# A change to a kernel

A Trainium2 kernel in Tile. Each change is traced through the code before it is run; then its result is given, and at the end why.

## The inputs

From the reference program:

~~~python
D_MODEL = 1024
BATCH = 1
SEQ = 2048
DEPTH = 1
DEC_BATCH = 8
DEC_SEQ = 1
PAST_LEN = 16384
PAGE_SIZE = 128
EPS = 1e-6
D_LRU = D_MODEL
LRU_BLOCKS = 8
LRU_BW = D_LRU // LRU_BLOCKS
LRU_C = 8.0
CONV_W = 4
GLA_HEADS = 4
GLA_DV = D_MODEL // GLA_HEADS
GLA_DK = GLA_DV // 2
GLA_RANK = 16
GLA_TAU = 16.0
GLA_CHUNK = 64
D_GLA = GLA_HEADS * GLA_DV
D_MIX = D_LRU + D_GLA
IN_SIZES = (D_LRU, D_LRU, GLA_HEADS * GLA_DK, GLA_HEADS * GLA_DK, D_GLA, GLA_RANK, D_GLA)
D_IN = sum(IN_SIZES)
SPLITS = [int(s) for s in np.cumsum(IN_SIZES)[:-1]]
kernel_name = "hymba_rglru_gla_adaln_step"
_drawn_inputs = setup_inputs
def setup_inputs(seed: int = 0) -> dict:
    key = jax.random.key(seed)
    ks = jax.random.split(key, 24)
    nrm = lambda k, s, sc: jax.random.normal(k, s, jnp.float32) * sc
    u = jax.random.uniform(ks[14], (DEPTH, D_LRU), jnp.float32, 0.9, 0.999)
    s = u ** (1.0 / LRU_C)
    lru_lambda = jnp.log(s) - jnp.log1p(-s)
    return {
        "x_prompt": nrm(ks[0], (BATCH, SEQ, D_MODEL), 1.0),
        "x_sample": nrm(ks[1], (DEC_BATCH, DEC_SEQ, D_MODEL), 1.0),
        "state_lru_h": nrm(ks[2], (DEPTH, DEC_BATCH, D_LRU), 0.5),
        "state_lru_conv": nrm(ks[3], (DEPTH, DEC_BATCH, CONV_W - 1, D_LRU), 1.0),
        "state_gla": nrm(ks[4], (DEPTH, DEC_BATCH, GLA_HEADS, GLA_DK, GLA_DV), 1.0),
        "c_prompt": nrm(ks[5], (BATCH, D_MODEL), 1.0),
        "c_sample": nrm(ks[6], (DEC_BATCH, D_MODEL), 1.0),
        "g_norm": 1.0 + nrm(ks[7], (DEPTH, D_MODEL), 0.02),
        "w_ada": nrm(ks[8], (DEPTH, D_MODEL, 3 * D_MODEL), 0.5 * D_MODEL ** -0.5),
        "b_ada": nrm(ks[9], (DEPTH, 3 * D_MODEL), 0.02),
        "w_in": nrm(ks[10], (DEPTH, D_MODEL, D_IN), D_MODEL ** -0.5),
        "conv_w": nrm(ks[11], (DEPTH, CONV_W, D_LRU), CONV_W ** -0.5),
        "conv_b": nrm(ks[12], (DEPTH, D_LRU), 0.02),
        "w_gate_x": nrm(ks[13], (DEPTH, LRU_BLOCKS, LRU_BW, LRU_BW), LRU_BW ** -0.5),
        "b_gate_x": nrm(ks[15], (DEPTH, D_LRU), 0.02),
        "w_gate_a": nrm(ks[16], (DEPTH, LRU_BLOCKS, LRU_BW, LRU_BW), LRU_BW ** -0.5),
        "b_gate_a": nrm(ks[17], (DEPTH, D_LRU), 0.02),
        "lru_lambda": lru_lambda,
        "w_gla_g2": nrm(ks[18], (DEPTH, GLA_RANK, GLA_HEADS * GLA_DK), GLA_RANK ** -0.5),
        "b_gla_g2": nrm(ks[19], (DEPTH, GLA_HEADS * GLA_DK), 0.02),
        "g_gla_norm": 1.0 + nrm(ks[20], (DEPTH, GLA_HEADS, GLA_DV), 0.02),
        "w_out": nrm(ks[21], (DEPTH, D_MIX, D_MODEL), D_MIX ** -0.5),
        "g_final": 1.0 + nrm(ks[22], (D_MODEL,), 0.02),
    }
def setup_inputs(seed=0):
    import zlib
    import numpy as np
    out = dict(_drawn_inputs(seed))
    spreads = {}
    factors = {'b_gate_x': 8.0, 'b_gate_a': 8.0, 'b_gla_g2': 5.926, 'g_gla_norm': 8.0, 'g_final': 2.796}
    for name, (base, spread) in spreads.items():
        noise = np.random.default_rng([zlib.crc32(name.encode()), seed]).standard_normal(out[name].shape)
        drawn = base * np.exp(spread * noise) if base else spread * noise
        out[name] = __import__('jax').numpy.asarray(drawn.astype(out[name].dtype))
    for name, factor in factors.items():
        out[name] = (out[name] * factor).astype(out[name].dtype)
    return out
~~~

## The kernel

This version passes the check below. Parts that the changes do not touch are left out, as marked.

~~~python
# ... lines 1 to 5 stand in the diff
from concourse._compat import with_exitstack
F32 = mybir.dt.float32
F32R = mybir.dt.float32r
I32 = mybir.dt.int32
AF = mybir.ActivationFunctionType
OP = mybir.AluOpType
P = 128
D = 1024
KT = D // P
T = 2048
TH = T // 2
NS = 8
H = 4
DK = 128
DV = 256
# ... lines 21 to 28 stand in the diff
SEGS = (((0, 512), (512, 512)), ((0, 384), (384, 384), (768, 264)))
HEADS = (3, 0, 1, 2)
LRU_TILES = ((0,), (1, 2), (3, 4), (5, 6, 7))
def dram(ap, off, pattern):
    return bass.AP(tensor=ap.tensor, offset=ap.offset + off, ap=pattern)
@with_exitstack
def hybrid_kernel(ctx, tc, i, o):
    nc = tc.nc
    V, S, G, PE, SP = nc.vector, nc.scalar, nc.gpsimd, nc.tensor, nc.sync
    const = ctx.enter_context(tc.tile_pool(name="const", bufs=1))
    dpool = ctx.enter_context(tc.tile_pool(name="dpool", bufs=1, space=bass.MemoryType.DRAM))
    psum = ctx.enter_context(tc.tile_pool(name="psum", bufs=1, space=bass.MemoryType.PSUM))
    def acc():
        return psum.tile([P, 512], F32, tag="acc", name="acc", bufs=4)
    def tps():
        return psum.tile([P, 512], F32, tag="tp", name="tp", bufs=2)
# ... lines 45 to 47 left out
    ident = const.tile([P, P], F32, name="ident")
    p1 = ExitStack()
    cp = p1.enter_context(tc.tile_pool(name="cp", bufs=1))
    hnp = p1.enter_context(tc.tile_pool(name="hnp", bufs=1))
    wp = p1.enter_context(tc.tile_pool(name="wp", bufs=2))
    xp = p1.enter_context(tc.tile_pool(name="xp", bufs=2))
    xp.tile([P, PAD_XP], F32, name="pad", bufs=1)
    jp = xp.tile([P, 512], I32, tag="f512", name="jp")[:, :P]
    G.iota(jp, pattern=[[1, P]], base=0, channel_multiplier=-1)
    V.tensor_scalar(ident, jp, 0.0, None, op0=OP.is_equal)
# ... lines 58 to 72 left out
    vecT = cp.tile([P, KT, NROW], F32, name="vecT")
    sc = cp.tile([P, KT, 32], F32, tag="sc", name="sc")
    V.memset(sc, 0.0)
    Gm = cp.tile([P, KT, 9], F32, name="Gm")
    Sh = cp.tile([P, KT, 9], F32, name="Sh")
    gsc = cp.tile([P, KT], F32, name="gsc")
    hbx = cp.tile([P, KT], F32, name="hbx")
    hba = cp.tile([P, KT], F32, name="hba")
    lc2 = cp.tile([P, KT], F32, name="lc2")
    lc4 = cp.tile([P, KT], F32, name="lc4")
    St = [cp.tile([P, DV], F32, name=f"S{h}") for h in range(H)]
# ... lines 84 to 89 stand in the diff
        x = pool.tile([P, 16], F32, tag="rs_x", name="rs_x", bufs=1)[:rows, :n]
        V.tensor_scalar(x, ss, scale, EPS, op0=OP.mult, op1=OP.add)
        V.tensor_scalar(t.bitcast(I32), x.bitcast(I32), 1, None, op0=OP.logical_shift_right)
        V.tensor_scalar(y.bitcast(I32), t.bitcast(I32), -1, 0x5F3759DF, op0=OP.mult, op1=OP.add)
        for it in range(3):
            V.tensor_tensor(t, y, y, op=OP.mult)
            V.scalar_tensor_tensor(t, t, -0.5, x, op0=OP.mult, op1=OP.mult)
            V.scalar_tensor_tensor(out if it == 2 else y, t, 1.5, y, op0=OP.add, op1=OP.mult)
    gls = hnp.tile([48, TH + NS], F32R, name="gls")
    hnp.tile([P, PAD], F32, name="pad")
    hh = hnp.tile([P, KT, TH + 64], F32R, name="hh")
    hl = hnp.tile([P, KT, TH + 64], F32R, name="hl")
# ... lines 102 to 116 stand in the diff
            pt = tps().rearrange("p (k t) -> p k t", k=2)
            f = xp.tile([P, 2, 256], F32, tag="f512", name="hnf")
            for kt in range(2):
                for j in range(2):
                    PE.transpose(pt[:, kt, j * P:(j + 1) * P],
                                 xt[j][:, (k2 + kt) * P:(k2 + kt + 1) * P], ident)
            S.activation(f[:, 0], pt[:, 0], AF.Identity, scale=Gm[:, k2, 8:9], bias=Sh[:, k2, 8:9])
# ... lines 124 to 129 stand in the diff
            q = 2 * g + j
            if q in (0, 1, 7):
                x = xp.tile([P, TH + NS], F32, tag="xt", name="xt")[:, :D]
            elif q == 2:
                x = gp.tile([P, D], F32, tag="on", name="xo")
            else:
                x = gp.tile([P, D], F32, tag="vh" if q < 5 else "vl", name="xv", bufs=2)
            t0 = TH + q * P
            SP.dma_start(x, i["x_prompt"][0, t0:t0 + P])
            xt.append(x)
        normalize(xp, xt)
        return xt
    fs = cp.tile([P, KT, NS], F32, name="fs")
    def modulate_samples(pool, xn):
        pt = tps()[:, :64].rearrange("p (k b) -> p k b", b=NS)
        for kt in range(KT):
            PE.transpose(pt[:, kt], xn[:NS, kt * P:(kt + 1) * P], ident[:NS, :NS])
        V.tensor_tensor(fs, pt, Gm[:, :, :NS], op=OP.mult)
        V.tensor_tensor(fs, fs, Sh[:, :, :NS], op=OP.add)
    def hn_sample():
        c = slice(TH, TH + NS)
# ... lines 151 to 174 stand in the diff
    def value_mm(ps, c, w, n, kts):
        for kt in range(*kts):
            hi, lo, _ = w[kt // 4]
            PE.matmul(ps, hh[:, kt, c], hi[:, kt % 4], start=kt == 0, stop=False)
# ... lines 179 to 272 stand in the diff
        la = st.tile([P, KT], F32, name="la")
        lb = st.tile([P, KT], F32, name="lb")
        S.activation(la, vecT[:, :, R_LAM], AF.Abs)
        S.activation(la, la, AF.Exp, scale=-1.0)
        S.activation(la, la, AF.Ln, bias=1.0)
        V.tensor_scalar(lb, vecT[:, :, R_LAM], 0.0, None, op0=OP.min)
# ... lines 279 to 285 stand in the diff
        V.tensor_tensor(ml[:, 0:1], ml[:, 0:1], ml[:, 1:2], op=OP.mult)
        V.tensor_scalar(ml[:, 1:2], ml[:, 0:1], -1.0, 1.0, op0=OP.mult, op1=OP.add)
        V.tensor_copy(g2h, g2r)
# ... lines 289 to 309 stand in the diff
            a, b = hh[:, kt, c0:c0 + n], hl[:, kt, c0:c0 + n]
# ... lines 311 to 317 stand in the diff
        (G if half == 1 and ct in LRU_TILES[3][1:] else S).dma_start(
            mixd[t0:t0 + npr // P, :, ct].rearrange("t p c -> p t c"),
            y[:, :npr].rearrange("p (t c) -> p t c", c=P))
        if npr < n:
            V.tensor_copy(mixs[:, ct, :NS], y[:, npr:n])
    pend = []
    clock = [0, 0]
    def after(units, fn, gla=False):
        clock[1] += 1
        heapq.heappush(pend, (clock[0] + units, clock[1], fn, gla))
    def tick(units=1.0):
# ... lines 329 to 335 left out
        while any(e[3] for e in pend):
# ... lines 337 to 340 left out
    def ada_gate():
        pg = acc()
        def step(kt):
            w = xp.tile([P, TH + NS], F32, tag="xt", name="xt")[:, :D]
            SP.dma_start(w, i["w_ada"][0, kt * P:(kt + 1) * P, 2 * D:])
            def mm():
                for g in range(4):
                    PE.matmul(pg[32 * g:32 * g + 32, :256], sc[:, kt], w[:, g * 256:(g + 1) * 256],
                              start=kt == 0, stop=kt == KT - 1)
                if kt + 2 < KT:
                    step(kt + 2)
                if kt == KT - 1:
                    gr = xp.tile([P, 512], F32, tag="f512", name="gr")[:, :256]
                    S.copy(gr, pg[:, :256])
                    SP.dma_start(gated, gr)
# ... lines 356 to 373 stand in the diff
        vs = gp.tile([P, DV], F32, tag="os", name="vs")
        ps = acc()
        for kt in range(KT):
            raw = w[kt // 4][2]
            for g in range(4):
                PE.matmul(ps[32 * g:32 * g + NS, :n4], fs[:, kt], raw[:, kt % 4, g * n4:(g + 1) * n4],
                          start=kt == 0, stop=kt == KT - 1)
        for g in range(4):
            r = slice(32 * g, 32 * g + NS)
            (S.copy if g % 2 else V.tensor_copy)(vs[r, :min(n4, DV - g * n4)], ps[r, :min(n4, DV - g * n4)])
        for g in range(4):
            c = slice(g * n4, min((g + 1) * n4, DV))
# ... lines 386 to 411 stand in the diff
        ps = acc()
        PE.matmul(ps[:, :n], g2s[:, h * DK:(h + 1) * DK], gls[:, c0:c0 + n], start=True, stop=True)
        ps = ps[:, :n]
        b2 = vecT[:, h, R_BG2:R_BG2 + 1]
        xb = gp.tile([P, 512], F32, tag="xb", name="xb", bufs=3)[:, :n]
        e = gp.tile([P, 512], F32, tag="e", name="e", bufs=2)[:, :n]
        S.activation(e, ps, AF.Abs, bias=b2)
        V.tensor_scalar(xb, ps, b2, 0.0, op0=OP.add, op1=OP.min)
        S.activation(e, e, AF.Exp, scale=-1.0)
# ... lines 421 to 431 stand in the diff
            S.activation(smp[:, 2], b[:, npr:n], AF.Exp, scale=1.0 / 16)
        b3 = b[:, :npr].rearrange("p (c t) -> p c t", t=P)
        for c in range(nch):
            V.tensor_tensor_scan(b3[:, c], b3[:, c], b3[:, c], 0.0, op0=OP.add, op1=OP.bypass)
        f = gp.tile([P, 8], F32, tag="f", name="f", bufs=3)
        V.tensor_copy(f[:, 0:1], b3[:, 0, 63:64])
        V.tensor_tensor(f[:, 1:1 + nch], b3[:, :, 127], b3[:, :, 63], op=OP.subtract)
        if nch > 1:
            V.tensor_tensor(f[:, 1:nch], f[:, 1:nch], b3[:, 1:, 63], op=OP.add)
        mid = gp.tile([P, 4], F32, tag="mid", name="mid")
        V.tensor_copy(mid[:, :nch], b3[:, :, 63])
        S.activation(f[:, :1 + nch], f[:, :1 + nch], AF.Exp, scale=1.0 / 16)
        V.tensor_tensor(b3, b3, mid[:, :nch, None].to_broadcast([P, nch, P]), op=OP.subtract)
        e2 = gp.tile([P, 512], F32, tag="e", name="e", bufs=2)
# ... lines 446 to 461 stand in the diff
        return e1, e2, f, smp
    def gla_start(half, h, s, prep):
        qi, ki, f, _ = prep
        c0, n = SEGS[half][s]
        nch = min(n, TH - c0) // P
        first = half == 0 and s == 0
        pa = tps()
        pk = tps()
        for c in range(nch):
            t = slice(c * P, (c + 1) * P)
# ... lines 472 to 479 left out
        kT = [xp.tile([P, 512], F32R, tag="f512", name="kTh"), gp.tile([P, 512], F32R, tag="kTl", name="kTl")]
        S.copy(kT[0][:, :nch * P], pk[:, :nch * P])
        V.tensor_tensor(kT[1][:, :nch * P], pk[:, :nch * P], kT[0][:, :nch * P].bitcast(F32), op=OP.subtract)
        on = gp.tile([P, 4, DV], F32, tag="on", name="on")
        ss = gp.tile([P, 4], F32, tag="oss", name="oss")
# ... lines 485 to 487 left out
    def gla_chunk(half, h, s, c, prep, run, v):
        qi, _, f, _ = prep
        kT, on, ss = run
        first = half == 0 and s == 0 and c == 0
        t = slice(c * P, (c + 1) * P)
        pkv = psum.tile([P, 512], F32, tag="kv", name="pkv", bufs=1)[:, :DV]
        tt = SEGS[half][s][0] // P + c
        vh, vl = [x[tt // 4][:, tt % 4] for x in v]
# ... lines 496 to 498 left out
        po = psum.tile([P, 512], F32, tag="o", name="po", bufs=1)[:, :DV]
# ... lines 500 to 510 left out
    def gla_norm(nch, run):
        _, on, ss = run
        rs = gp.tile([P, 4], F32, tag="ors", name="ors")
# ... lines 514 to 516 left out
    def sample_state(h, smp, b0, st):
        if b0 == 0:
            st[:] = [cp.tile([P, NS, 32], F32, tag="sc", name="qm"), gp.tile([P, DV], F32, tag="os", name="os")]
            V.memset(st[0], 0.0)
        qm, os_ = st
        po = psum.tile([P, 512], F32, tag="o", name="po", bufs=1)[:, :DV]
        vb = xp.tile([P, 4, DV], F32, tag="xt", name="xt")
        SP.dma_start(vb, dram(vsd, (h * NS + b0) * DV, [[0, P], [DV, 4], [1, DV]]))
        s0 = xp.tile([P, 4, DV], F32, tag="xt", name="xt")
# ... lines 526 to 537 left out
        V.tensor_tensor(os_, os_, po, op=OP.add)
        ss = gp.tile([P, 4], F32, tag="oss2", name="oss2")
        rs = gp.tile([P, 4], F32, tag="ors2", name="ors2")
# ... lines 541 to 544 left out
        ps = project(w, c0, n)
        z = lp.tile([P, 512], F32, tag="zs", name="zs", bufs=4)[:, :n]
        S.activation(z, ps, AF.Tanh, scale=0.5)
        V.scalar_tensor_tensor(z, z, 1.0, ps, op0=OP.add, op1=OP.mult)
        return z
    def gla_out(half, h, s, on, os_, zs):
        c0, n = SEGS[half][s]
        nch = min(n, TH - c0) // P
        for dt in range(2):
            pt = tps()
            for c in range(nch):
                PE.transpose(pt[:, c * P:(c + 1) * P], on[:, c, dt * P:(dt + 1) * P], ident)
            if os_ is not None:
                PE.matmul(pt[:, nch * P:n], os_[:, dt * P:(dt + 1) * P], sel4, start=True, stop=True)
            ct = 2 * h + dt
            z = zs[dt]
            V.scalar_tensor_tensor(z, pt[:, :n], gsc[:, ct:ct + 1], z, op0=OP.mult, op1=OP.mult)
# ... lines 562 to 570 stand in the diff
            if c == 0:
                prep[s, "run"] = gla_start(half, h, s, prep[s])
                after(1.5 if half else 1, lambda: chunks(s, 1), True)
                return
            gla_chunk(half, h, s, c - 1, prep[s], prep[s, "run"], v)
            if c < nch:
                after(1, lambda: chunks(s, c + 1), True)
                return
            gla_norm(nch, prep[s, "run"])
            after(2.5 if half else 1 if s + 1 < ns else 2, lambda: finish(s), True)
            if s + 1 < ns:
                after(0, lambda: chunks(s + 1, 0), True)
            elif half == 1:
                SP.dma_start(o[4][0, 0, h], St[h])
        def finish(s):
            if (s, 1) not in zs or (s == 2 and os_[0] is None):
                after(1, lambda: finish(s), True)
                return
            gla_out(half, h, s, prep[s, "run"][1], os_[0] if s == 2 else None, [zs[s, 0], zs[s, 1]])
        def sample(smp, b0):
# ... lines 591 to 607 stand in the diff
            for dt in range(2):
                zs[s, dt] = silu2(wz[dt], c0, n)
                tick()
    def lru_units(half, last_a=None):
        n = TH + half * NS
        n_ = slice(0, n)
        pr = slice(0, TH)
        sm = slice(TH, TH + NS)
        def t_(tag, dt=F32, extra=0):
            return lp.tile([P, TH + NS + extra], dt, tag=tag, name=tag)
        def conv(j, s, xa, cv, xh, xl):
            c0, sn = SEGS[half][s]
# ... lines 620 to 668 left out
        def out(j, s, h, z):
# ... lines 670 to 672 left out
            c0, sn = SEGS[half][s]
# ... lines 674 to 677 left out
        def xa_load(j):
# ... lines 679 to 686 left out
            raw = lp.tile([P, 2, P], F32, tag="wgr", name="wgr")
# ... lines 688 to 691 left out
            parts[j] = dpool.tile([P, 2, 2, P], F32, tag=f"wg{j}", name="parts")
            SP.dma_start(parts[j], wg.bitcast(F32))
            return t
        def xa_unit(t, s):
# ... lines 696 to 702 left out
            c0, sn = SEGS[half][s]
# ... lines 704 to 711 left out
        def za_unit(t, s):
            c0, sn = SEGS[half][s]
# ... lines 714 to 717 left out
    def lru(half, js):
        xa_load, xa_unit, za_load, za_unit = lru_units(half)
        ss = range(len(SEGS[half]))
# ... lines 721 to 727 left out
    def lru_last_a(js):
        xa_load, xa_unit, za_load, za_unit = lru_units(0)
        xt = [hn_load(0)]
# ... lines 731 to 756 left out
    mp = ctx.enter_context(tc.tile_pool(name="mp", bufs=1, side="right", reuse_waits="tile"))
# ... lines 758 to 770 left out
    def load_mix(tt, pool, raw, pieces=((0, 8), (8, KM))):
# ... lines 772 to 785 left out
        return mp.tile([P, D], F32, tag="raw", name="mr", bufs=2).rearrange("p (k t) -> p k t", t=P)
# ... lines 787 to 789 left out
        raws[k] = pool.tile([P, D], F32, tag=tag, name="raw", bufs=bufs)
# ... lines 791 to 794 left out
        V.tensor_tensor(wol[k], raws[k], woh[k].bitcast(F32), op=OP.subtract)
# ... lines 796 to 808 left out
    xa_load, xa_unit, za_load, za_unit = lru_units(
        1, lambda: xp.tile([P, TH + NS], F32, tag="xt", name="xt"))
# ... lines 811 to 821 left out
    wo = ctx.enter_context(tc.tile_pool(name="wo", bufs=1, reuse_waits="tile"))
# ... lines 823 to 843 left out
        V.tensor_tensor(gbc, gbc, bgt, op=OP.add)
# ... lines 845 to 855 left out
    class Out:
        def __init__(self, tt, m=P):
            self.m = m
            self.x = wo.tile([P, D], F32, tag="x", name="x", bufs=3)[:m]
            self.r = [wo.tile([P, 512], F32, tag="f512", name="r", bufs=2)[:m] for _ in range(2)]
            self.ss = wo.tile([P, 4], F32, tag="ss", name="ss")[:m]
            self.n = 0
            src = i["x_prompt"][0, tt * P:(tt + 1) * P] if tt < 16 else i["x_sample"].rearrange("b s d -> (b s) d")
            self.dst = o[0][0, tt * P:(tt + 1) * P] if tt < 16 else o[1].rearrange("b s d -> (b s) d")
            SP.dma_start(self.x, src)
        def piece(self, c, ps, g):
# ... lines 867 to 870 left out
            junk = wo.tile([P, 512], mybir.dt.bfloat16, tag="junk", name="junk")
# ... lines 872 to 880 left out
        def finish(self):
            m, b, ss = self.m, self.ss[:, 3:4], self.ss[:, self.n - 1:self.n]
# ... lines 883 to 895 left out
    def state_outputs():
        for n in range(2):
            pt = tps()
# ... lines 899 to 906 left out
    ps = {(tt, n): acc() for tt in range(2) for n in range(2)}
# ... lines 908 to 918 left out
        for tt, z1 in ((0, q + 1), (1, q + 1 - 2)):
# ... lines 920 to 936 left out
    for n in range(2):
        pt = tps()
# ... lines 939 to 946 left out
    for tt in range(2, 16):
        x = Out(tt)
        for c in lasts if tt == 15 else halves:
            pt = acc()[:, :c.stop - c.start]
# ... lines 951 to 976 left out
~~~

## The check

Each version is built for the chip and then run in the instruction-level simulator with its race detector on. The run must end, and the outputs must be finite and agree with the reference within bounds. A version can fail by a data race, a semaphore race, a deadlock, NaN or inf, wrong values, a read of memory that it has not written, or a refusal by the build. The simulator fills memory that was never written with NaN and refuses most reads of bytes that still belong to an earlier tile. Tile gives a tile its slot at its first write; tiles of one tag take their slots in the order in which the code first writes them, while other ready work may be reordered; a deadlock over slots is found when the kernel is built. The race detector takes semaphore waits and drains, with what follows from them, as order. Queue order serves between TensorE's matmuls and transposes, except in the row-tile case below; on another engine it does not order a compute instruction's write after an earlier compute instruction's read, whatever the distance. It also counts as data races, when nothing orders them, two engines on one PSUM bank and 32-partition quadrant, reads included; two matmuls from different row tiles of one tiling mode into one bank and quadrant; and two Pool instructions in which different Q7 cores both read or both write the same 16 partitions, the cores being counted from each operand's start partition. A wait on an engine's compute instruction covers its earlier compute instructions. Most reads of SBUF or PSUM bytes last written under another tensor's name are refused, padding included.

## Change 1, to the kernel above

~~~diff
--- before.py
+++ after.py
@@ -1,5 +1,5 @@
 import heapq
-from contextlib import ExitStack
+from contextlib import ExitStack, contextmanager
 import concourse.bass as bass
 import concourse.tile as tile
 from concourse import mybir
@@ -21,8 +21,8 @@
 RANK = 16
 EPS = 1e-6
 XA, ZA, Q0, K0, V0, GLR, ZG = 0, 1024, 2048, 2560, 3072, 4096, 4112
-R_CONV, R_H0, R_GN, R_CW, R_CB, R_BX, R_BA, R_LAM, R_BADA, R_GG, R_BG2 = (
-    0, 24, 32, 33, 37, 38, 39, 40, 41, 44, 45)
+R_BADA, R_GN, R_CONV, R_H0, R_CW, R_CB, R_BX, R_BA, R_LAM, R_GG, R_BG2 = (
+    0, 3, 4, 28, 36, 40, 41, 42, 43, 44, 45)
 NROW = 46
 KM = 16
 PAD, PAD_XP, PAD_WO = 16, 32, 32
@@ -84,6 +84,19 @@
     xac = cp.tile([P, KT, 3], F32, name="xac")
     hc = cp.tile([P, KT], F32, name="hc")
     g2s = cp.tile([48, H * DK], F32R, name="g2s")
+    last = {}
+    @contextmanager
+    def in_order():
+        traced = nc.cur_bb.bb.instructions
+        before = {id(x) for x in traced}
+        yield
+        for x in list(traced):
+            if id(x) in before or x.engine == SP.engine:
+                continue
+            if x.engine in last:
+                tc.add_manual_dep(x, last[x.engine].name, mybir.DependencyInfo(
+                    mybir.DependencyClass.NoSync, mybir.DependencyReason.DATA), reason="in_order")
+            last[x.engine] = x
     def rsqrt(pool, out, ss, n, rows, scale):
         y = pool.tile([P, 16], F32, tag="rs_y", name="rs_y", bufs=1)[:rows, :n]
         t = pool.tile([P, 16], F32, tag="rs_t", name="rs_t", bufs=1)[:rows, :n]
@@ -102,15 +115,21 @@
     def square_sum(pool, out, x, m, n, tag="f512"):
         junk = pool.tile([P, 1024], mybir.dt.bfloat16, tag=tag, name="junk", bufs=2)
         S.activation(junk[:m, :n], x, AF.Square, accum_out=out)
+    def squares(pool, xt, m=P, tag="f512", ss=None, j0=0):
+        if ss is None:
+            ss = pool.tile([P, 4], F32, tag="ss", name="ss", bufs=2)
+        for j, x in enumerate(xt, j0):
+            square_sum(pool, ss[:m, j:j + 1], x[:m], m, D, tag)
+        return ss
+    def scales(pool, ss, n, m=P):
+        rs = pool.tile([P, 4], F32, tag="rs", name="rs", bufs=2)
+        rsqrt(pool, rs[:m, :n], ss[:m, :n], n, m, 1.0 / D)
+        return rs
+    def times(xt, rs, m=P, j0=0):
+        for j, x in enumerate(xt, j0):
+            V.tensor_scalar(x[:m], x[:m], rs[:m, j:j + 1], None, op0=OP.mult)
     def normalize(pool, xt, m=P, tag="f512"):
-        ss = pool.tile([P, 4], F32, tag="ss", name="ss", bufs=2)
-        rs = pool.tile([P, 4], F32, tag="rs", name="rs", bufs=2)
-        n = len(xt)
-        for j, x in enumerate(xt):
-            square_sum(pool, ss[:m, j:j + 1], x[:m], m, D, tag)
-        rsqrt(pool, rs[:m, :n], ss[:m, :n], n, m, 1.0 / D)
-        for j, x in enumerate(xt):
-            V.tensor_scalar(x[:m], x[:m], rs[:m, j:j + 1], None, op0=OP.mult)
+        times(xt, scales(pool, squares(pool, xt, m, tag), len(xt), m), m)
     def modulate(xt, g, kts):
         c = slice(g * 256, (g + 1) * 256)
         for k2 in range(kts[0], kts[1], 2):
@@ -124,6 +143,23 @@
             S.activation(f[:, 1], pt[:, 1], AF.Identity, scale=Gm[:, k2 + 1, 8:9], bias=Sh[:, k2 + 1, 8:9])
             G.tensor_scalar(hh[:, k2:k2 + 2, c], f, 1.0, 0.0, op0=OP.mult, op1=OP.add)
             V.tensor_tensor(hl[:, k2:k2 + 2, c], f, hh[:, k2:k2 + 2, c].bitcast(F32), op=OP.subtract)
+    def turn(xt, k):
+        pt = tps()
+        for m, kt in enumerate(k):
+            for j, x in enumerate(xt):
+                PE.transpose(pt[:, (m * len(xt) + j) * P:(m * len(xt) + j + 1) * P], x[:, kt * P:(kt + 1) * P], ident)
+        return pt
+    def apply(pt, t0, k, m):
+        c = slice(t0 * P, (t0 + m) * P)
+        f = xp.tile([P, 512], F32, tag="f512", name="hnf")
+        w = m * P
+        for j, kt in enumerate(k):
+            S.activation(f[:, j * w:(j + 1) * w], pt[:, j * w:(j + 1) * w], AF.Identity,
+                         scale=Gm[:, kt, 8:9], bias=Sh[:, kt, 8:9])
+        h, l = [y[:, k[0]:k[-1] + 1, c] for y in (hh, hl)]
+        f = f.rearrange("p (k t) -> p k t", t=w)
+        G.tensor_scalar(h, f, 1.0, 0.0, op0=OP.mult, op1=OP.add)
+        V.tensor_tensor(l, f, h.bitcast(F32), op=OP.subtract)
     def hn_load(g):
         xt = []
         for j in range(2):
@@ -151,24 +187,37 @@
         V.tensor_copy(hh[:, :, c], fs)
         V.tensor_tensor(hl[:, :, c], fs, hh[:, :, c].bitcast(F32), op=OP.subtract)
     parts = {}
-    def weights(col, n, k0=0, nk=KT, samples=False):
+    stores, splits = [], []
+    def weights(col, n, k0=0, nk=KT, samples=False, both=None, later=False):
         q = 48 if n == DV else 0
         c = slice(q, q + nk * n)
-        both = wp.tile([P, 2, 1088], F32R, tag="w", name="w", bufs=3)
+        if both is None:
+            both = wp.tile([P, 2, 1088], F32R, tag="w", name="w", bufs=3)
         hi, lo = [both[:, j, c].rearrange("p (k n) -> p k n", n=n) for j in range(2)]
         known = (col, k0) in parts
         raw = None
         if samples or not known:
             raw = wp.tile([P, 1088], F32, tag="wr", name="wr")[:, :nk * n].rearrange("p (k n) -> p k n", n=n)
             SP.dma_start(raw, i["w_in"][0, k0 * P:(k0 + nk) * P, col:col + n].rearrange("(k p) n -> p k n", p=P))
+        split = [lambda: S.copy(hi, raw),
+                 lambda: V.tensor_tensor(lo, raw, hi.bitcast(F32), op=OP.subtract)]
         if known:
             SP.dma_start(both[:, :, c].bitcast(F32), parts[col, k0])
         else:
-            S.copy(hi, raw)
-            V.tensor_tensor(lo, raw, hi.bitcast(F32), op=OP.subtract)
+            splits.extend(split)
+            if not later:
+                split_parts()
             parts[col, k0] = dpool.tile([P, 2, nk * n], F32, tag=f"w{col}_{k0}", name="parts")
-            SP.dma_start(parts[col, k0], both[:, :, c].bitcast(F32))
+            stores.append((parts[col, k0], both[:, :, c].bitcast(F32)))
+            if not later:
+                store_parts()
         return hi, lo, raw
+    def split_parts(n=2):
+        for _ in range(n):
+            splits.pop(0)()
+    def store_parts():
+        while stores:
+            SP.dma_start(*stores.pop(0))
     def value_weights(h, samples):
         n = DV + (RANK if h == HEADS[0] else 0)
         return [weights(V0 + h * DV, n, k0, 4, samples) for k0 in (0, 4)]
@@ -179,94 +228,32 @@
             PE.matmul(ps, hh[:, kt, c], lo[:, kt % 4], start=False, stop=False)
             PE.matmul(ps, hl[:, kt, c], hi[:, kt % 4], start=False, stop=kt == KT - 1)
     begun = {}
-    def begin_values(tts):
+    def begin_values(tts, kts):
         for tt in tts:
-            begun[tt] = acc() if tt < 4 else psum.tile([P, 512], F32, tag="o", name="po", bufs=1)
-            value_mm(begun[tt][:, :DV + RANK], slice(tt * P, (tt + 1) * P), wv0, DV + RANK, (0, 4))
-    with tc.tile_pool(name="start", bufs=1) as st:
-        xt0 = [xp.tile([P, TH + NS], F32, tag="xt", name="xt")[:, :D] if 4 <= t < 6 else
-               st.tile([P, D], F32, name=f"x{t}") for t in range(8)]
-        def load_x(t):
-            SP.dma_start(xt0[t], i["x_prompt"][0, t * P:(t + 1) * P])
-        wa = []
-        def load_ada(hf, kt):
-            w = st.tile([P, 2, 512], F32, tag="wada", name="wada", bufs=8)
-            SP.dma_start(w, dram(i["w_ada"], kt * P * 3 * D + hf * 512, [[3 * D, P], [D, 2], [1, 512]]))
-            wa.append(w)
-        crow = st.tile([P, D], F32, tag="crow", name="crow")[:9]
-        rows = st.tile([NROW, D], F32, tag="rows", name="rows")
-        V.memset(rows, 0.0)
-        SP.dma_start(crow[:NS], i["c_sample"])
-        SP.dma_start(crow[NS:], i["c_prompt"])
-        early = [
-            (R_BADA, 3, D, i["b_ada"].rearrange("a (r d) -> (a r) d", r=3)), (R_GN, 1, D, i["g_norm"]),
-            (R_CONV, 24, D, i["state_lru_conv"].rearrange("a b j d -> (a b j) d")),
-            (R_H0, 8, D, i["state_lru_h"][0]), (R_CW, 4, D, i["conv_w"][0]), (R_CB, 1, D, i["conv_b"]),
-            (R_BX, 1, D, i["b_gate_x"]), (R_BA, 1, D, i["b_gate_a"]), (R_LAM, 1, D, i["lru_lambda"]),
-            (R_GG, 1, D, i["g_gla_norm"].rearrange("a h d -> a (h d)")), (R_BG2, 1, 512, i["b_gla_g2"])]
-        def load_rows(a, b):
-            for r, n, w, src in early[a:b]:
-                SP.dma_start(rows[r:r + n, :w], src)
+            if tt not in begun:
+                begun[tt] = acc()
+            value_mm(begun[tt][:, :DV + RANK], slice(tt * P, (tt + 1) * P), wv0, DV + RANK, kts)
+    stx = ExitStack()
+    st = stx.enter_context(tc.tile_pool(name="start", bufs=1))
+    def x_pair(n):
+        x = st.tile([P, 2, D], F32, tag=f"x{n % 2}", name="x")
+        return [x[:, 0], x[:, 1]]
+    xt0 = x_pair(0) + x_pair(1)
+    def load_x(t):
+        SP.dma_start(xt0[t], i["x_prompt"][0, t * P:(t + 1) * P])
+    crow = st.tile([P, D], F32, tag="crow", name="crow")[:9]
+    rows = st.tile([NROW, D], F32, tag="rows", name="rows")
+    g2r = st.tile([48, 512], F32, name="g2r")
+    bsc = st.tile([P, KT], F32, name="bsc")
+    def load_rows(q, rws):
+        for r, n, w, src in rws:
+            q.dma_start(rows[r:r + n, :w], src)
+    def vectors(a, b):
+        pv = tps().rearrange("p (k r) -> p k r", r=64)
         for kt in range(KT):
-            load_ada(0, kt)
-            load_rows(2 * kt, 2 * kt + 2)
-            if kt == 4:
-                load_x(0)
-                load_x(1)
-        load_x(2)
-        wv0 = [weights(V0 + HEADS[0] * DV, DV + RANK, 0, 4)]
-        for t in (3, 4, 5):
-            load_x(t)
-        for kt in range(KT):
-            if kt == 6:
-                load_x(6)
-                wv0.append(weights(V0 + HEADS[0] * DV, DV + RANK, 4, 4))
-            load_ada(1, kt)
-        load_x(7)
-        xsr = st.tile([P, D], F32, tag="crow", name="xsr")
-        SP.dma_start(xsr[:NS], i["x_sample"].rearrange("b s d -> (b s) d"))
-        g2r = st.tile([48, 512], F32, name="g2r")
-        SP.dma_start(g2r, dram(i["w_gla_g2"], 0, [[0, 3], [H * DK, RANK], [1, H * DK]]))
-        pc = tps()[:, :72].rearrange("p (k r) -> p k r", r=9)
-        for kt in range(KT):
-            PE.transpose(pc[:, kt], crow[:, kt * P:(kt + 1) * P], ident[:9, :9])
-        s9 = sc[:, :, :9]
-        S.activation(s9, pc, AF.Tanh, scale=0.5)
-        V.scalar_tensor_tensor(s9, s9, 1.0, pc, op0=OP.add, op1=OP.mult)
-        V.tensor_scalar(s9, s9, 0.5, None, op0=OP.mult)
-        bsc = st.tile([P, KT], F32, name="bsc")
-        def vectors():
-            pv = tps().rearrange("p (k r) -> p k r", r=64)
-            for kt in range(KT):
-                PE.transpose(pv[:, kt, :NROW], rows[:, kt * P:(kt + 1) * P], ident[:NROW, :NROW])
-            V.tensor_copy(vecT, pv[:, :, :NROW])
-            V.tensor_scalar(bsc, vecT[:, :, R_BADA + 1], 1.0, None, op0=OP.add)
-        def ada(hf):
-            pa = psum.tile([P, 512], F32, tag="kv", name="pa", bufs=1)
-            for kt in range(KT):
-                for q in range(2):
-                    for n in range(2):
-                        g = 2 * q + n
-                        w = wa[hf * KT + kt][:, n].rearrange("p (c q m) -> p c q m", c=2, q=2)[:, :, q]
-                        PE.matmul(pa[32 * g:32 * g + 32, :256], sc[:, kt], w, start=kt == 0, stop=kt == KT - 1)
-            ar = st.tile([P, 256], F32, tag="ar", name="ar")
-            V.tensor_copy(ar, pa[:, :256])
-            pt = tps()[:, :256]
-            for c in range(2):
-                PE.transpose(pt[:, c * P:(c + 1) * P], ar[:, c * P:(c + 1) * P], ident)
-            pt = pt.rearrange("p (k n r) -> p k n r", k=4, n=2)
-            k = slice(4 * hf, 4 * hf + 4)
-            V.tensor_tensor(Sh[:, k], pt[:, :, 0, :9], vecT[:, k, R_BADA:R_BADA + 1].to_broadcast([P, 4, 9]), op=OP.add)
-            V.tensor_tensor(Gm[:, k], pt[:, :, 1, :9], bsc[:, k, None].to_broadcast([P, 4, 9]), op=OP.add)
-            V.tensor_tensor(Gm[:, k], Gm[:, k], vecT[:, k, R_GN:R_GN + 1].to_broadcast([P, 4, 9]), op=OP.mult)
-        vectors()
-        ada(0)
-        normalize(st, xt0[0:2], P, "junk")
-        normalize(st, xt0[2:4], P, "junk")
-        modulate(xt0[0:2], 0, (0, 4))
-        begin_values((0, 1))
-        modulate(xt0[2:4], 1, (0, 4))
-        begin_values((2, 3))
+            PE.transpose(pv[:, kt, :b], rows[:b, kt * P:(kt + 1) * P], ident[:b, :b])
+        V.tensor_copy(vecT[:, :, a:b], pv[:, :, a:b])
+    def constants():
         V.tensor_scalar(hbx, vecT[:, :, R_BX], 0.5, None, op0=OP.mult)
         V.tensor_scalar(hba, vecT[:, :, R_BA], 0.5, None, op0=OP.mult)
         V.tensor_scalar(gsc, vecT[:, :, R_GG], 0.5, None, op0=OP.mult)
@@ -279,7 +266,8 @@
         V.tensor_tensor(la, lb, la, op=OP.subtract)
         V.tensor_scalar(lc2, la, 4.0, None, op0=OP.mult)
         V.tensor_scalar(lc4, la, -2.0, None, op0=OP.mult)
-        g2h = st.tile([48, 512], F32R, tag="rows", name="g2h")
+    def rank_weights():
+        g2h = st.tile([48, 512], F32R, name="g2h")
         ml = st.tile([P, 2], F32, name="ml")
         V.tensor_scalar(ml[:, 0:1], jc, -float(RANK), None, op0=OP.is_le)
         V.tensor_scalar(ml[:, 1:2], jc, -2.0 * RANK, None, op0=OP.is_gt)
@@ -289,21 +277,168 @@
         V.tensor_tensor(g2r, g2r, g2h.bitcast(F32), op=OP.subtract)
         V.tensor_scalar(g2r, g2r, ml[:48, 0:1], None, op0=OP.mult)
         V.scalar_tensor_tensor(g2s, g2h.bitcast(F32), ml[:48, 1:2], g2r, op0=OP.mult, op1=OP.add)
-        normalize(st, xt0[4:6], P, "junk")
-        modulate(xt0[4:6], 2, (0, 4))
-        begin_values((4,))
-        ada(1)
-        for g in range(2):
-            modulate(xt0[2 * g:2 * g + 2], g, (4, 8))
-        modulate(xt0[4:6], 2, (4, 8))
-        normalize(st, xt0[6:8], P, "junk")
-        modulate(xt0[6:8], 3, (0, 8))
-        normalize(st, [xsr], NS, "junk")
-        modulate_samples(st, xsr)
-    lp = p1.enter_context(tc.tile_pool(name="lp", bufs=1, reuse_waits="tile"))
+    with tc.tile_pool(name="ada", bufs=1, side="right") as ap:
+        wa = []
+        def load_ada(c):
+            for kt in (0, 4):
+                for n in range(2):
+                    w = ap.tile([P, 4, 256], F32, tag="wada", name="wada", bufs=8)
+                    SP.dma_start(w, dram(i["w_ada"], kt * P * 3 * D + n * D + c * 256,
+                                         [[3 * D, P], [P * 3 * D, 4], [1, 256]]))
+                    wa.append(w)
+        SP.dma_start(crow[:NS], i["c_sample"])
+        SP.dma_start(crow[NS:], i["c_prompt"])
+        G.memset(rows, 0.0)
+        load_rows(SP, [
+            (R_BADA, 3, D, i["b_ada"].rearrange("a (r d) -> (a r) d", r=3)), (R_GN, 1, D, i["g_norm"])])
+        load_x(0)
+        load_x(1)
+        load_ada(0)
+        wv0 = [weights(V0 + HEADS[0] * DV, DV + RANK, 0, 4, later=True)]
+        load_x(2)
+        load_x(3)
+        load_rows(G, [
+            (R_CONV, 24, D, i["state_lru_conv"].rearrange("a b j d -> (a b j) d")),
+            (R_H0, 8, D, i["state_lru_h"][0]), (R_CW, 4, D, i["conv_w"][0]), (R_CB, 1, D, i["conv_b"]),
+            (R_BX, 1, D, i["b_gate_x"]), (R_BA, 1, D, i["b_gate_a"]), (R_LAM, 1, D, i["lru_lambda"]),
+            (R_GG, 1, D, i["g_gla_norm"].rearrange("a h d -> a (h d)")), (R_BG2, 1, 512, i["b_gla_g2"])])
+        S.dma_start(g2r, dram(i["w_gla_g2"], 0, [[0, 3], [H * DK, RANK], [1, H * DK]]))
+        load_ada(1)
+        wv0.append(weights(V0 + HEADS[0] * DV, DV + RANK, 4, 4, later=True))
+        load_ada(2)
+        load_ada(3)
+        pc = tps()[:, :72].rearrange("p (k r) -> p k r", r=9)
+        s9 = sc[:, :, :9]
+        pa = psum.tile([P, 4, P], F32, tag="kv", name="pa", bufs=1)
+        def ada(c, kts):
+            for kt in range(*kts):
+                for q in range(2):
+                    for n in range(2):
+                        g = 2 * q + n
+                        PE.matmul(pa[32 * g:32 * g + 32, c], sc[:, kt],
+                                  wa[4 * c + kt // 4 * 2 + n][:, kt % 4, q * P:(q + 1) * P],
+                                  start=kt == 0, stop=kt == KT - 1)
+        def ada_end(c):
+            ar = st.tile([P, P], F32, tag="ar", name="ar", bufs=2)
+            V.tensor_copy(ar, pa[:, c])
+            pt = psum.tile([P, 512], F32, tag="o", name="pt", bufs=1)[:, :P]
+            PE.transpose(pt, ar, ident)
+            pt = pt.rearrange("p (k n r) -> p k n r", k=2, n=2)
+            k = slice(2 * c, 2 * c + 2)
+            V.tensor_tensor(Sh[:, k], pt[:, :, 0, :9], vecT[:, k, R_BADA:R_BADA + 1].to_broadcast([P, 2, 9]), op=OP.add)
+            V.tensor_tensor(Gm[:, k], pt[:, :, 1, :9], bsc[:, k, None].to_broadcast([P, 2, 9]), op=OP.add)
+            V.tensor_tensor(Gm[:, k], Gm[:, k], vecT[:, k, R_GN:R_GN + 1].to_broadcast([P, 2, 9]), op=OP.mult)
+        with in_order():
+            for kt in range(KT):
+                PE.transpose(pc[:, kt], crow[:, kt * P:(kt + 1) * P], ident[:9, :9])
+            S.activation(s9, pc, AF.Tanh, scale=0.5)
+            V.scalar_tensor_tensor(s9, s9, 1.0, pc, op0=OP.add, op1=OP.mult)
+            V.tensor_scalar(s9, s9, 0.5, None, op0=OP.mult)
+            ada(0, (0, 4))
+            normalize(st, xt0[0:2], P, "junk")
+            vectors(0, 4)
+            V.tensor_scalar(bsc, vecT[:, :, R_BADA + 1], 1.0, None, op0=OP.add)
+            ada(0, (4, KT))
+            pt = turn(xt0[0:2], (0, 1))
+            ada_end(0)
+            apply(pt, 0, (0, 1), 2)
+            split_parts()
+            begin_values((0, 1), (0, 2))
+            normalize(st, xt0[2:4], P, "junk")
+            ada(1, (0, 4))
+            apply(turn(xt0[2:4], (0, 1)), 2, (0, 1), 2)
+            ada(1, (4, KT))
+            for c in range(1, 4):
+                k = (2 * c, 2 * c + 1)
+                if c > 1:
+                    ada(c, (0, KT))
+                pt = [turn(xt0, (kt,)) for kt in k]
+                ada_end(c)
+                begin_values((2, 3) if c == 1 else range(4), (2 * c - 2, 2 * c))
+                if c == 2:
+                    split_parts(1)
+                    rank_weights()
+                for kt in k:
+                    apply(pt[kt % 2], 0, (kt,), 4)
+                if c == 1:
+                    split_parts(1)
+            vectors(4, NROW)
+    wkq0 = [weights(K0 + HEADS[0] * DK, DK, later=True)]
+    xt0 = [None] * 4 + [xp.tile([P, TH + NS], F32, tag="xt", name="xt")[:, :D] for t in range(2)] + x_pair(1)
+    load_x(4)
+    load_x(5)
+    load_x(6)
+    load_x(7)
+    wkq0.append(weights(Q0 + HEADS[0] * DK, DK, both=st.tile([P, 2, D], F32R, tag="x0", name="wq"), later=True))
+    xsr = st.tile([P, D], F32, tag="crow", name="xsr")
+    SP.dma_start(xsr[:NS], i["x_sample"].rearrange("b s d -> (b s) d"))
+    def first_head():
+        h = HEADS[0]
+        n = DV + RANK
+        v = vh, vl = new_values()
+        def evict(tt, ps):
+            hi, lo = vh[tt // 4][:, tt % 4], vl[tt // 4][:, tt % 4]
+            S.copy(hi, ps[:, :DV])
+            V.tensor_tensor(lo, ps[:, :DV], hi.bitcast(F32), op=OP.subtract)
+            return low_rank(ps[:, DV:n], slice(0, P), tt * P, st)
+        def second(g, u):
+            x = xt0[4 + 2 * g:6 + 2 * g]
+            apply(turn(x, (2 * u, 2 * u + 1)), 4 + 2 * g, (2 * u, 2 * u + 1), 2)
+        def pair(a, kts):
+            for kt in range(*kts):
+                for tt in (a, a + 1):
+                    if tt not in begun:
+                        begun[tt] = acc()
+                    value_mm(begun[tt][:, :n], slice(tt * P, (tt + 1) * P), wv0, n, (kt, kt + 1))
+        with in_order():
+            split_parts()
+            ranks = []
+            ss = squares(st, xt0[4:5], P, "junk")
+            for tt in range(4):
+                value_mm(begun[tt][:, :n], slice(tt * P, (tt + 1) * P), wv0, n, (6, KT))
+                ranks.append(evict(tt, begun[tt]))
+            squares(st, xt0[5:8], P, "junk", ss, 1)
+            def middle():
+                for f in ranks:
+                    f()
+                rs = scales(st, ss, 4)
+                times(xt0[4:6], rs)
+                split_parts()
+                return rs
+            pk, rs = project(wkq0[0], 0, 512, middle)
+            d1 = gla_decay(0, h, 0, True)
+            second(0, 0)
+            second(0, 1)
+            dec = gla_decay(0, h, 0, False, d1)
+            times(xt0[6:8], rs, P, 2)
+            pq = project(wkq0[1], 0, 512)
+            second(0, 2)
+            second(0, 3)
+            prep = gla_qk(0, h, 0, None, None, dec, pk, pq)
+            pair(4, (0, 4))
+            second(1, 0)
+            second(1, 1)
+            pair(4, (4, KT))
+            second(1, 2)
+            second(1, 3)
+            ranks = [evict(tt, begun[tt]) for tt in (4, 5)]
+            pair(6, (0, KT))
+            ranks += [evict(tt, begun[tt]) for tt in (6, 7)]
+        store_parts()
+        with tc.issue_after(last[V.engine]), tc.issue_after(last[S.engine]):
+            normalize(st, [xsr], NS, "junk")
+        def rest():
+            for f in ranks:
+                f()
+        return v, prep, rest
     gpx = ExitStack()
     gp = gpx.enter_context(tc.tile_pool(name="gp", bufs=1, side="right", reuse_waits="tile"))
-    def project(w, c0, n):
+    lp = None
+    def open_lp():
+        nonlocal lp
+        stx.close()
+        lp = p1.enter_context(tc.tile_pool(name="lp", bufs=1, reuse_waits="tile"))
+    def project(w, c0, n, mid=None):
         hi, lo, _ = w
         ps = acc()
         for kt in range(KT):
@@ -311,7 +446,9 @@
             PE.matmul(ps[:, :n], hi[:, kt], a, start=kt == 0, stop=False)
             PE.matmul(ps[:, :n], hi[:, kt], b, start=False, stop=False)
             PE.matmul(ps[:, :n], lo[:, kt], a, start=False, stop=kt == KT - 1)
-        return ps[:, :n]
+            if mid and kt == 3:
+                r = mid()
+        return (ps[:, :n], r) if mid else ps[:, :n]
     def spill(y, ct, half, c0, n):
         npr = min(n, TH - c0)
         t0 = (half * TH + c0) // P
@@ -356,18 +493,20 @@
             after(1.5, mm)
         step(0)
         step(1)
-    def low_rank(src, r, t0):
+    def low_rank(src, r, t0, pool=None):
         m = r.stop - r.start
-        g48 = gp.tile([P, 48], F32R, tag="g48", name="g48", bufs=2)
+        g48 = (pool or gp).tile([P, 48], F32R, tag="g48", name="g48", bufs=4 if pool else 2)
         V.tensor_copy(g48[r, :RANK], src)
         V.tensor_copy(g48[r, RANK:2 * RANK], src)
         V.tensor_tensor(g48[r, 2 * RANK:], src, g48[r, :RANK].bitcast(F32), op=OP.subtract)
         q = t0 // P % 4
-        if q == 0:
-            pt48[0] = tps()
-        PE.transpose(pt48[0][:48, q * P:q * P + m], g48[r].bitcast(F32), ident[r, r])
-        if q == 3 or t0 == TH:
-            V.tensor_copy(gls[:, t0 - q * P:t0 + m], pt48[0][:48, :q * P + m])
+        def turn48():
+            if q == 0:
+                pt48[0] = tps()
+            PE.transpose(pt48[0][:48, q * P:q * P + m], g48[r].bitcast(F32), ident[r, r])
+            if q == 3 or t0 == TH:
+                V.tensor_copy(gls[:, t0 - q * P:t0 + m], pt48[0][:48, :q * P + m])
+        return turn48
     pt48 = [None]
     def sample_values(h, w, n):
         n4 = n // 4
@@ -386,26 +525,24 @@
             SP.dma_start(vsd[h][:, c], vs[32 * g:32 * g + NS, :c.stop - c.start])
         if n > DV:
             r = slice(96, 96 + NS)
-            low_rank(ps[r, DV - 3 * n4:n4], r, TH)
+            low_rank(ps[r, DV - 3 * n4:n4], r, TH)()
+    def new_values():
+        return [[gp.tile([P, 4, DV], F32R, tag=tag, name=tag, bufs=2) for _ in range(2)] for tag in ("vh", "vl")]
     def values(half, h, w):
         first = h == HEADS[0]
         n = DV + (RANK if first else 0)
-        vh, vl = [[gp.tile([P, 4, DV], F32R, tag=tag, name=tag, bufs=2) for _ in range(2)] for tag in ("vh", "vl")]
+        vh, vl = new_values()
         if half == 1:
             sample_values(h, w, n)
         for tt in range(8):
             c = slice(tt * P, (tt + 1) * P)
-            if half == 0 and first and tt in begun:
-                ps = begun[tt]
-                value_mm(ps[:, :n], c, w, n, (4, KT))
-            else:
-                ps = acc()
-                value_mm(ps[:, :n], c, w, n, (0, KT))
+            ps = acc()
+            value_mm(ps[:, :n], c, w, n, (0, KT))
             hi, lo = vh[tt // 4][:, tt % 4], vl[tt // 4][:, tt % 4]
             S.copy(hi, ps[:, :DV])
             V.tensor_tensor(lo, ps[:, :DV], hi.bitcast(F32), op=OP.subtract)
             if first:
-                low_rank(ps[:, DV:n], slice(0, P), tt * P)
+                low_rank(ps[:, DV:n], slice(0, P), tt * P)()
             tick(0.5)
         return vh, vl
     def decay(h, c0, n):
@@ -421,11 +558,14 @@
         S.activation(e, e, AF.Ln, bias=1.0)
         V.tensor_tensor(xb, xb, e, op=OP.subtract)
         return xb
-    def gla_decay(half, h, s):
+    def gla_decay(half, h, s, begin=None, b=None):
         c0, n = SEGS[half][s]
         nch = min(n, TH - c0) // P
         npr = nch * P
-        b = decay(h, c0, n)
+        if b is None:
+            b = decay(h, c0, n)
+        if begin:
+            return b
         smp = None
         if npr < n:
             smp = gp.tile([P, 3, NS], F32, tag="smp", name="smp")
@@ -446,16 +586,18 @@
         S.activation(e2[:, :npr], b[:, :npr], AF.Exp, scale=-1.0 / 16)
         S.activation(b[:, :npr], b[:, :npr], AF.Exp, scale=1.0 / 16)
         return b, e2, f, smp
-    def gla_qk(half, h, s, wq, wk, dec):
+    def gla_qk(half, h, s, wq, wk, dec, pk=None, pq=None):
         c0, n = SEGS[half][s]
         npr = min(n, TH - c0)
         e1, e2, f, smp = dec
-        pk = project(wk, c0, n)
+        if pk is None:
+            pk = project(wk, c0, n)
         V.tensor_tensor(e2[:, :npr], pk[:, :npr], e2[:, :npr], op=OP.mult)
         if smp is not None:
             V.tensor_copy(smp[:, 1], pk[:, npr:n])
         tick()
-        pq = project(wq, c0, n)
+        if pq is None:
+            pq = project(wq, c0, n)
         V.scalar_tensor_tensor(e1[:, :npr], pq[:, :npr], DK ** -0.5, e1[:, :npr], op0=OP.mult, op1=OP.mult)
         if smp is not None:
             V.tensor_scalar(smp[:, 0], pq[:, npr:n], DK ** -0.5, None, op0=OP.mult)
@@ -562,9 +704,13 @@
             spill(z, 8 + ct, half, c0, n)
     def gla_head(half, h, wv=None):
         ns = len(SEGS[half])
-        v = values(half, h, wv or value_weights(h, half == 1))
-        wk = weights(K0 + h * DK, DK)
-        wq = weights(Q0 + h * DK, DK)
+        if wv:
+            wk, wq = wkq0
+            v, prep0, rest = first_head()
+        else:
+            v = values(half, h, value_weights(h, half == 1))
+            wk = weights(K0 + h * DK, DK)
+            wq = weights(Q0 + h * DK, DK)
         prep, zs, os_, state = {}, {}, [None], []
         def chunks(s, c):
             nch = min(SEGS[half][s][1], TH - SEGS[half][s][0]) // P
@@ -591,17 +737,27 @@
             sample_state(h, smp, b0, state)
             if b0:
                 os_[0] = state[1]
-        dec = gla_decay(half, h, 0)
+        if not wv:
+            dec = gla_decay(half, h, 0)
         for s in range(ns):
-            prep[s] = gla_qk(half, h, s, wq, wk, dec)
+            if wv and s == 0:
+                prep[s] = prep0
+                rest()
+            else:
+                prep[s] = gla_qk(half, h, s, wq, wk, dec)
             if s + 1 < ns:
                 dec = gla_decay(half, h, s + 1)
             if s == 0:
-                after(1, lambda: chunks(0, 0), True)
+                after(2 if wv else 1, lambda: chunks(0, 0), True)
             tick()
         if half == 1:
             after(1, lambda: sample(prep[2][3], 0), True)
             after(3, lambda: sample(prep[2][3], 4), True)
+        if wv:
+            modulate_samples(st, xsr)
+            with tc.issue_after(last[V.engine]), tc.issue_after(last[S.engine]):
+                constants()
+            open_lp()
         wz = [weights(ZG + (2 * h + dt) * P, P) for dt in range(2)]
         for s in range(ns):
             c0, n = SEGS[half][s]
~~~

### Trace

1. Hunks in order.
- Imports: `contextmanager`.
- `R_*` are renumbered: BADA 0-2, GN 3, CONV 4-27, H0 28-35, CW 36-39, CB/BX/BA/LAM/GG/BG2 40-45; NROW 46.
- `in_order` chains instructions per engine, SP excepted, with NoSync edges.
- `normalize` is split into `squares`, `scales`, `times`. `turn` and `apply` are new (tags tp, f512).
- `weights` gains `both` and `later`, with queues `splits` and `stores`.
- The start block becomes pool `st`, kept open through the first head, and a right-side pool `ada` (`wada`, 8 bufs). `pa` is one kv bank in four column groups, and `ada_end` uses the o bank.
- `first_head` is new. `lp` opens late. `project` gains `mid`; `low_rank` returns a deferred `turn48`.
- `gla_decay`, `gla_qk` and `gla_head` take precomputed parts.

2. Row map. The counts 3+1+24+8+4+1+1+1+1+1+1 make 46. `G.memset(rows, 0.0)` precedes all row loads, so the half-width BG2 row is defined. `vectors(0, 4)` transposes `rows[:4]` and copies columns 0:4. The first `ada_end` reads only columns 0 and 3, and `bsc` reads column 1. `vectors(4, NROW)` writes 4:46 before `first_head` reads `R_BG2`. Every vecT column is written before its printed readers.

3. `ada` indexing. `load_ada(c)` appends (kt 0,n0), (kt 0,n1), (kt 4,n0), (kt 4,n1). For c=0, kt=0, n=1 the index is 1; for c=1, kt=5, n=0 it is 4+2+0=6, inner 1; for c=3, kt=7, n=1 it is 12+2+1=15, inner 3. Group g=2q+n puts columns c*256+q*128 in quadrant g. After the transpose, `(k n r)` with r=32 gives k=q, n=shift or scale, matching `k = slice(2 * c, 2 * c + 2)`. The values agree.

4. Does a start in `pa` harm another group? A first matmul clears the written-bits of the whole bank in its quadrant, as the PSUM page of the Trainium skill says. Group c=0 runs kt 0-3 then 4-7, and `ada_end(0)` copies it before `ada(1, (0, 4))` is traced. Groups 1, 2 and 3 follow one another likewise, so no group is open when another starts, and finished data stays. The VectorE read of `pa[:, c]` and the next PE write share a bank; Tile's bank tracking serialises them. The four g outputs are column tiles in different quadrants, all with 128 rows.

5. `wada` slots. c=0 and c=1 fill eight. `load_ada(2)` waits for `ada(0)` matmuls, `load_ada(3)` for `ada(1)`. On SP, x0-x3 and both value raws are traced before `load_ada(2)`. `ada(1)` in the PE chain is preceded by the turn of x2,x3 and by `begin_values((0, 1), (0, 2))`, which need wv0[0]. All of these are loaded earlier, so no cycle forms.

6. Splits by hand. The queue is wv0[0] hi, lo; wv0[1] hi, lo. `split_parts()` takes two before the first values. At the end of c=1 one (wv0[1] hi); at c=2 one (lo). `begin_values` at c=1 uses kt 0-1 for tokens 2,3; at c=2 kt 2-3; at c=3 kt 4-5, the first use of wv0[1], already split. `first_head` pops wk's two, then runs kt 6-7. `middle` pops wq's two before `project(wkq0[1], ...)`. Later plain `weights` calls find an empty queue and pop their own pair.

7. Are hh and hl ready? `begin_values((0, 1), (0, 2))` needs k 0,1 of tokens 0,1: `apply(pt, 0, (0, 1), 2)`; c=1 values need k 0,1 of tokens 2,3: the one at t0=2. c=2 needs k 2,3, applied in c=1; c=3 needs 4,5, applied in c=2; the head needs 6,7, applied in c=3. For one kt and four tiles, w=512, f is [P,512], and h is [P,1,512]; for two kt, w=256 and h is [P,2,256]. Both fit.

8. PSUM slots with forced order. Tag tp has two. c=1..3 hold two turns, while `ada_end` uses tag o, so a third is not needed. Tag acc has four: begun 0-3 fill them and nothing else asks before `evict`. Then pk, the decay ps and pq take three; tiles 4,5 are opened after `gla_qk` has read pk and pq, and 6,7 make four with all earlier ones freed. The `turn48` calls in `middle` use one tp, closed at q=3. Following trace order always frees the slot in time.

9. SBUF reuse. `x_pair(1)` takes tag x1 again; `load_x(6)` waits for the c=3 turns. wq's pair takes x0, [P,2,1024] in 8 KiB, first written in `middle`. Its hi and lo fill all 1024 columns, so the store reads only its own bytes. `wr` has two bufs: wk's raw waits on wv0[0]'s splits, wq's on wv0[1]'s, both in the first block. Tag w holds wv0[0], wv0[1] and wk: three of three. The next w tile is wz, after `store_parts()`.

10. g48: four tiles in st for tt 0-3, released by `middle`; four more for tt 4-7, released by `rest()`. Columns 0:512 of gls are written before `gla_decay(0, h, 0, True)`, and 512:1024 by `rest()` before `gla_decay(half, h, s + 1)`. `g2s` is written at c=2.

11. Norm sums: column 0 from x4, columns 1-3 via `j0=1`, `scales` over four, `times` with j0=0 then 2. These match. The second `rs` buffer leaves room for the xsr normalisation, which comes after the last use.

12. Does anything in st outlive `stx.close()`? wq is last read by `gla_qk` for s=1, xsr by `modulate_samples`, la and lb inside `constants()`. All are traced before `open_lp()`. `lp` is None until then. The printed `gla_head` first uses it for zs afterwards; a queued `finish` waits on zs. The caller order is in left-out lines.

13. Space: st is 8+8+4+4+2+4+2+1+0.75 KiB plus small tiles, about 35 KiB, beside gp where lp later stands. lp has four zs (8 KiB) and several 4 KiB tiles, partly unseen. With `ada` (32 KiB) the start is near the old start block. The total cannot be formed.

14. Do NoSync edges replace real waits on VectorE or ScalarE? Same-engine read-after-write needs a semaphore, by the VectorE page. The edges add issue order; no printed line removes a tracked dependency. Edges follow trace order only, so they are acyclic.

15. Operands: GpSimd reads f and rows in SBUF only. The DMAs moved to G and S are plain fp32 copies. Transposes with 4 or 46 input rows use an identity of the same size.

16. Weighing: no fault was found. The riskiest access is the reuse of bank `pa` across four groups while VectorE reads it, closed by `V.tensor_copy(ar, pa[:, c])` being traced before the next group's first matmul. Residual risk lies in forced order against slots, and in space. The forecast is a pass.

Verdict before the run: it passes the check (chance of passing: 77 in 100).

### Result

The version passed the check. It also gave the right result on a Trainium2 chip.

## Why change 1 passed

A near version deadlocked:

~~~text
DeadlockException: Deadlock detected!
Tile qm_6156 (needed by I-6158, InstMemset from kernel.py::662) is waiting for a slot of tag 'sc' of pool 'cp' (bufs=1); all of that tag's slots are held by sc_99.
Tile g2h_482 (needed by I-488, InstTensorCopy from kernel.py::276) is waiting for a slot of tag 'rows' of pool 'start' (bufs=1); all of that tag's slots are held by rows_126.
Tile wr_1148 (needed by I-1149, InstDMACopy from kernel.py::201) is waiting for a slot of tag 'wr' (without tag= or offset=, a tile's tag is its name) of pool 'wp' (bufs=2); all of that tag's slots are held by wr_593, wr_604.
[cut]
~~~

From that version to this one:

~~~diff
--- before.py
+++ after.py
@@ -268,5 +268,5 @@
         V.tensor_scalar(lc4, la, -2.0, None, op0=OP.mult)
     def rank_weights():
-        g2h = st.tile([48, 512], F32R, tag="rows", name="g2h")
+        g2h = st.tile([48, 512], F32R, name="g2h")
         ml = st.tile([P, 2], F32, name="ml")
         V.tensor_scalar(ml[:, 0:1], jc, -float(RANK), None, op0=OP.is_le)
@@ -756,5 +756,6 @@
         if wv:
             modulate_samples(st, xsr)
-            constants()
+            with tc.issue_after(last[V.engine]), tc.issue_after(last[S.engine]):
+                constants()
             open_lp()
         wz = [weights(ZG + (2 * h + dt) * P, P) for dt in range(2)]
~~~

The place that could most easily have broken is `rank_weights()`, called at c == 2 inside `in_order()`. Its `V.tensor_copy(g2h, g2r)` stands in the VectorE chain before the `apply` calls of c = 2. In the near version g2h had `tag="rows"`, one slot, still needed by rows: `vectors(4, NROW)` transposes rows as the last PE work of the block.

That closes a cycle. The g2h copy waits for those transposes to release rows. In the PE chain they come after `begin_values` of c = 3, kt 4 and 5. Those matmuls read hl, which the `V.tensor_tensor` in the c = 2 `apply` writes, and the chain puts that after the g2h copy. The message names this pair: g2h_482 waits for tag 'rows', held by rows_126. The waits of qm_6156 and wr_1148 are likely downstream.

The line that keeps this version right is `g2h = st.tile([48, 512], F32R, name="g2h")`: g2h has its own slot and waits for no release. In the kernel before the change the shared tag was safe because the only `vectors()` was traced ahead of g2h and `in_order` did not exist.

The rule, from the code and the message: a slot's first write must not precede, through forced engine order, work that the old tile's last reader needs. The `issue_after` around `constants()` has no visible part in this cycle; each hunk alone was not run.

The trace in hindsight. The forecast was right. Steps 5 to 9, on slots, splits and PSUM under forced order, carried it, but no step set g2h against rows. Step 14's "Edges follow trace order only, so they are acyclic" closes too little: the near version has the same `in_order` edges, and with slot releases they form a cycle. Step 5's "`ada(1)` in the PE chain is preceded by the turn of x2,x3" is false for kt 0 to 3; only `ada(1, (4, KT))` follows that turn. Step 15's "GpSimd reads f and rows" is wrong for rows: `G.memset(rows, 0.0)` and the loads on G write rows, still in SBUF, so its conclusion stands. The other counts hold, 46 rows and the `wa` indices among them. Steps 12 and 13 rested partly on left-out lines. The pass settles the doubts on space and slots left in step 16.

To carry over. When manual edges fix each engine's order, take every tile that shares a slot and check that the old tile's last reader needs nothing issued behind the new tile's first write; acyclic edges alone do not show this.
